# Schedule of the last four attention bodies (projection pieces, head-pair outputs, bias loads), and one shared tile for the sample-query squares

A Trainium2 kernel in raw Bass, reviewed for correctness before it was run.

## The reference

~~~python
import math
import jax, jax.numpy as jnp
from jax import lax
import numpy as np
D_MODEL = 2048
BATCH = 1
SEQ = 256
DEPTH = 1
DEC_BATCH = 1
DEC_SEQ = 32
PAST_LEN = 128
CHUNK = 64
HEAD_DIM = 64
H_A = 12
KV_A = 4
H_IDX = 8
D_IDX = 64
TOPK_MAX = 256
H_B = 10
KV_B = 2
WINDOW = 128
B_PREV = WINDOW // CHUNK
H_C = 10
C_PREV = 8
C_REACH = C_PREV * CHUNK
C_MAX_REL = 256
D_MIX = (H_A + H_B + H_C) * HEAD_DIM
D_FF = 5504
N_BUCKETS = 32
T5_MAX_DIST = 1024
EPS = 1e-6
NEG = -1e30
ATTN_SCALE = HEAD_DIM ** -0.5
IDX_SCALE = (H_IDX * D_IDX) ** -0.5
SPLIT_WIDTHS = (H_A * HEAD_DIM, KV_A * HEAD_DIM, KV_A * HEAD_DIM, H_IDX * D_IDX, D_IDX, H_IDX,
                H_B * HEAD_DIM, KV_B * HEAD_DIM, KV_B * HEAD_DIM,
                H_C * HEAD_DIM, H_C * HEAD_DIM, H_C * HEAD_DIM)
D_IN = sum(SPLIT_WIDTHS)
kernel_name = 'hybrid_streaming_encoder_step'
def rmsnorm(x, g):
    xf = x.astype(jnp.float32)
    y = xf * lax.rsqrt(jnp.mean(xf * xf, axis=-1, keepdims=True) + EPS)
    return (y * g.astype(jnp.float32)).astype(x.dtype)
def swiglu_ffn(x, g, w_gate, w_up, w_down):
    h = rmsnorm(x, g)
    return (jax.nn.silu(h @ w_gate) * (h @ w_up)) @ w_down
def t5_bucket(rel):
    nb = N_BUCKETS // 2
    max_exact = nb // 2
    n = jnp.abs(rel)
    nf = jnp.maximum(n, max_exact).astype(jnp.float32)
    large = max_exact + (jnp.log(nf / max_exact) / math.log(T5_MAX_DIST / max_exact)
                         * (nb - max_exact)).astype(jnp.int32)
    large = jnp.minimum(large, nb - 1)
    return jnp.where(rel > 0, nb, 0) + jnp.where(n < max_exact, n, large)
def t5_bias(rel, table):
    return jnp.moveaxis(table[t5_bucket(rel)], -1, 0)
def clip_bias(rel, table):
    return jnp.moveaxis(table[jnp.clip(rel, -C_MAX_REL, C_MAX_REL) + C_MAX_REL], -1, 0)
def band_rel(n_prev):
    i = jnp.arange(CHUNK)[:, None]
    j = jnp.arange((n_prev + 1) * CHUNK)[None, :]
    return j - n_prev * CHUNK - i
def project(h, w_in, qk_g):
    B, T, _ = h.shape
    z = h @ w_in
    offs = np.cumsum(SPLIT_WIDTHS)[:-1].tolist()
    qa, ka, va, qi, ki, wi, qb, kb, vb, qc, kc, vc = jnp.split(z, offs, axis=-1)
    heads = lambda t, n: t.reshape(B, T, n, HEAD_DIM)
    qa = rmsnorm(heads(qa, H_A), qk_g[0])
    ka = rmsnorm(heads(ka, KV_A), qk_g[1])
    va = heads(va, KV_A)
    qi = qi.reshape(B, T, H_IDX, D_IDX)
    qb = rmsnorm(heads(qb, H_B), qk_g[2])
    kb = rmsnorm(heads(kb, KV_B), qk_g[3])
    vb = heads(vb, KV_B)
    qc = rmsnorm(heads(qc, H_C), qk_g[4])
    kc = rmsnorm(heads(kc, H_C), qk_g[5])
    vc = heads(vc, H_C)
    return qa, ka, va, qi, ki, wi, qb, kb, vb, qc, kc, vc
def attend(q, k, v, bias, mask, sinks):
    B, T, H, _ = q.shape
    KVH = k.shape[2]
    G = H // KVH
    qg = q.reshape(B, T, KVH, G, HEAD_DIM)
    s = jnp.einsum('btkgd,blkd->bkgtl', qg, k).astype(jnp.float32) * ATTN_SCALE
    s = s + bias.astype(jnp.float32).reshape(KVH, G, T, -1)
    if mask is not None:
        s = jnp.where(mask, s, NEG)
    if sinks is None:
        p = jax.nn.softmax(s, axis=-1)
    else:
        sk = sinks.astype(jnp.float32).reshape(KVH, G, 1, 1)
        m = jnp.maximum(jnp.max(s, axis=-1, keepdims=True), sk)
        e = jnp.exp(s - m)
        p = e / (jnp.sum(e, axis=-1, keepdims=True) + jnp.exp(sk - m))
    o = jnp.einsum('bkgtl,blkd->btkgd', p.astype(v.dtype), v)
    return o.reshape(B, T, H, HEAD_DIM)
def band_attention(q, k, v, n_prev, bias, sinks):
    B, S, H, _ = q.shape
    NC = S // CHUNK
    band = (n_prev + 1) * CHUNK
    pad = n_prev * CHUNK
    kp = jnp.pad(k, ((0, 0), (pad, 0), (0, 0), (0, 0)))
    vp = jnp.pad(v, ((0, 0), (pad, 0), (0, 0), (0, 0)))
    qc = jnp.moveaxis(q.reshape(B, NC, CHUNK, H, HEAD_DIM), 1, 0)
    def one(args):
        c, qb = args
        kb = lax.dynamic_slice_in_dim(kp, c * CHUNK, band, axis=1)
        vb = lax.dynamic_slice_in_dim(vp, c * CHUNK, band, axis=1)
        valid = jnp.arange(band) >= pad - c * CHUNK
        return attend(qb, kb, vb, bias, valid[None, None, None, None, :], sinks)
    out = lax.map(one, (jnp.arange(NC), qc))
    return jnp.moveaxis(out, 0, 1).reshape(B, S, H, HEAD_DIM)
def index_scores(qi, ki, wi):
    s = jax.nn.relu(jnp.einsum('bthd,bsd->bths', qi, ki).astype(jnp.float32))
    return jnp.einsum('bths,bth->bts', s, wi.astype(jnp.float32)) * IDX_SCALE
def sparse_attend(q, k, v, idx, valid, qpos, t5_a):
    B, T, H, _ = q.shape
    G = H // KV_A
    gather = jax.vmap(lambda rows, ii: rows[ii])
    ks = gather(k, idx)
    vs = gather(v, idx)
    qg = q.reshape(B, T, KV_A, G, HEAD_DIM)
    bias = t5_a[t5_bucket(idx - qpos[:, None])]
    bias = bias.reshape(B, T, -1, KV_A, G).transpose(0, 3, 4, 1, 2).astype(jnp.float32)
    s = jnp.einsum('btkgd,btnkd->bkgtn', qg, ks).astype(jnp.float32) * ATTN_SCALE + bias
    s = jnp.where(valid[:, None, None], s, NEG)
    p = jax.nn.softmax(s, axis=-1)
    o = jnp.einsum('bkgtn,btnkd->btkgd', p.astype(v.dtype), vs)
    return o.reshape(B, T, H, HEAD_DIM)
def dsa_prompt(qa, ka, va, qi, ki, wi, t5_a):
    B, S = qa.shape[:2]
    NB = S // CHUNK
    k_sel = min(TOPK_MAX, S // 4)
    kpos = jnp.arange(S)
    to_blocks = lambda t: jnp.moveaxis(t.reshape((B, NB, CHUNK) + t.shape[2:]), 1, 0)
    def one(args):
        c, qb, qib, wib = args
        qpos = c * CHUNK + jnp.arange(CHUNK)
        vis_end = (c + 1) * CHUNK
        sc = jnp.where(kpos < vis_end, index_scores(qib, ki, wib), NEG)
        _, idx = lax.top_k(sc, k_sel)
        return sparse_attend(qb, ka, va, idx, idx < vis_end, qpos, t5_a)
    out = lax.map(one, (jnp.arange(NB), to_blocks(qa), to_blocks(qi), to_blocks(wi)))
    return jnp.moveaxis(out, 0, 1).reshape(B, S, H_A, HEAD_DIM)
def dsa_sample(qa, ka, va, qi, ki, wi, t5_a, past_len):
    T = qa.shape[1]
    k_sel = min(TOPK_MAX, ka.shape[1] // 4)
    _, idx = lax.top_k(index_scores(qi, ki, wi), k_sel)
    valid = jnp.ones(idx.shape, dtype=bool)
    return sparse_attend(qa, ka, va, idx, valid, past_len + jnp.arange(T), t5_a)
def mixer_prompt(h, w_in, w_out, qk_g, sinks, c_table, t5_table):
    B, S, _ = h.shape
    qa, ka, va, qi, ki, wi, qb, kb, vb, qc, kc, vc = project(h, w_in, qk_g)
    oa = dsa_prompt(qa, ka, va, qi, ki, wi, t5_table[:, :H_A])
    ob = band_attention(qb, kb, vb, B_PREV, t5_bias(band_rel(B_PREV), t5_table[:, H_A:]), sinks)
    oc = band_attention(qc, kc, vc, C_PREV, clip_bias(band_rel(C_PREV), c_table), None)
    o = jnp.concatenate([oa.reshape(B, S, -1), ob.reshape(B, S, -1), oc.reshape(B, S, -1)], axis=-1) @ w_out
    state = (ka, va, ki, kb[:, -WINDOW:], vb[:, -WINDOW:], kc[:, -C_REACH:], vc[:, -C_REACH:])
    return o, state
def mixer_sample(h, c_ak, c_av, c_aki, c_bk, c_bv, c_ck, c_cv, w_in, w_out, qk_g, sinks, c_table, t5_table):
    B, T, _ = h.shape
    past_len = c_ak.shape[1]
    qa, ka, va, qi, ki, wi, qb, kb, vb, qc, kc, vc = project(h, w_in, qk_g)
    ka_all = jnp.concatenate([c_ak, ka], axis=1)
    va_all = jnp.concatenate([c_av, va], axis=1)
    ki_all = jnp.concatenate([c_aki, ki], axis=1)
    oa = dsa_sample(qa, ka_all, va_all, qi, ki_all, wi, t5_table[:, :H_A], past_len)
    n_b = c_bk.shape[1]
    kb_all = jnp.concatenate([c_bk, kb], axis=1)
    vb_all = jnp.concatenate([c_bv, vb], axis=1)
    rel_b = jnp.arange(n_b + T)[None, :] - n_b - jnp.arange(T)[:, None]
    ob = attend(qb, kb_all, vb_all, t5_bias(rel_b, t5_table[:, H_A:]), None, sinks)
    n_c = c_ck.shape[1]
    kc_all = jnp.concatenate([c_ck, kc], axis=1)
    vc_all = jnp.concatenate([c_cv, vc], axis=1)
    rel_c = jnp.arange(n_c + T)[None, :] - n_c - jnp.arange(T)[:, None]
    oc = attend(qc, kc_all, vc_all, clip_bias(rel_c, c_table), None, None)
    o = jnp.concatenate([oa.reshape(B, T, -1), ob.reshape(B, T, -1), oc.reshape(B, T, -1)], axis=-1) @ w_out
    state = (ka, va, ki, kb_all[:, -n_b:], vb_all[:, -n_b:], kc_all[:, -n_c:], vc_all[:, -n_c:])
    return o, state
def setup_inputs(seed: int = 0) -> dict:
    key = jax.random.key(seed)
    ks = jax.random.split(key, 20)
    nrm = lambda k, shape, s: jax.random.normal(k, shape, jnp.float32) * s
    n_b = min(WINDOW, PAST_LEN)
    n_c = min(C_REACH, PAST_LEN)
    return {
        'x_prompt': nrm(ks[0], (BATCH, SEQ, D_MODEL), 1.0),
        'x_sample': nrm(ks[1], (DEC_BATCH, DEC_SEQ, D_MODEL), 1.0),
        'cache_a_k': nrm(ks[2], (DEPTH, DEC_BATCH, PAST_LEN, KV_A, HEAD_DIM), 1.0),
        'cache_a_v': nrm(ks[3], (DEPTH, DEC_BATCH, PAST_LEN, KV_A, HEAD_DIM), 1.0),
        'cache_a_kidx': nrm(ks[4], (DEPTH, DEC_BATCH, PAST_LEN, D_IDX), 1.0),
        'cache_b_k': nrm(ks[5], (DEPTH, DEC_BATCH, n_b, KV_B, HEAD_DIM), 1.0),
        'cache_b_v': nrm(ks[6], (DEPTH, DEC_BATCH, n_b, KV_B, HEAD_DIM), 1.0),
        'cache_c_k': nrm(ks[7], (DEPTH, DEC_BATCH, n_c, H_C, HEAD_DIM), 1.0),
        'cache_c_v': nrm(ks[8], (DEPTH, DEC_BATCH, n_c, H_C, HEAD_DIM), 1.0),
        'w_in': nrm(ks[9], (DEPTH, D_MODEL, D_IN), D_MODEL ** -0.5),
        'w_out': nrm(ks[10], (DEPTH, D_MIX, D_MODEL), D_MIX ** -0.5),
        'qk_norm': 1.0 + nrm(ks[11], (DEPTH, 6, HEAD_DIM), 0.01),
        'sinks': nrm(ks[12], (DEPTH, H_B), 0.5),
        'c_rel_bias': nrm(ks[13], (DEPTH, 2 * C_MAX_REL + 1, H_C), 0.1),
        't5_rel_bias': nrm(ks[14], (N_BUCKETS, H_A + H_B), 0.1),
        'norm_gains': 1.0 + nrm(ks[15], (DEPTH, 3, D_MODEL), 0.01),
        'w_ffn_gate': nrm(ks[16], (DEPTH, 2, D_MODEL, D_FF), D_MODEL ** -0.5),
        'w_ffn_up': nrm(ks[17], (DEPTH, 2, D_MODEL, D_FF), D_MODEL ** -0.5),
        'w_ffn_down': nrm(ks[18], (DEPTH, 2, D_FF, D_MODEL), D_FF ** -0.5),
    }
def reference(x_prompt, x_sample, cache_a_k, cache_a_v, cache_a_kidx, cache_b_k, cache_b_v, cache_c_k, cache_c_v,
              w_in, w_out, qk_norm, sinks, c_rel_bias, t5_rel_bias, norm_gains, w_ffn_gate, w_ffn_up, w_ffn_down):
    xp = x_prompt
    xs = x_sample
    p_states = []
    s_states = []
    for l in range(DEPTH):
        lw = (w_in[l], w_out[l], qk_norm[l], sinks[l], c_rel_bias[l], t5_rel_bias)
        ffn1 = (norm_gains[l, 0], w_ffn_gate[l, 0], w_ffn_up[l, 0], w_ffn_down[l, 0])
        ffn2 = (norm_gains[l, 2], w_ffn_gate[l, 1], w_ffn_up[l, 1], w_ffn_down[l, 1])
        xp = xp + 0.5 * swiglu_ffn(xp, *ffn1)
        xs = xs + 0.5 * swiglu_ffn(xs, *ffn1)
        op, sp = mixer_prompt(rmsnorm(xp, norm_gains[l, 1]), *lw)
        os_, ss = mixer_sample(rmsnorm(xs, norm_gains[l, 1]), cache_a_k[l], cache_a_v[l], cache_a_kidx[l],
                               cache_b_k[l], cache_b_v[l], cache_c_k[l], cache_c_v[l], *lw)
        xp = xp + op
        xs = xs + os_
        xp = xp + 0.5 * swiglu_ffn(xp, *ffn2)
        xs = xs + 0.5 * swiglu_ffn(xs, *ffn2)
        p_states.append(sp)
        s_states.append(ss)
    p_ak, p_av, p_aki, p_bk, p_bv, p_ck, p_cv = [jnp.stack(t, axis=0) for t in zip(*p_states)]
    s_ak, s_av, s_aki, s_bk, s_bv, s_ck, s_cv = [jnp.stack(t, axis=0) for t in zip(*s_states)]
    return (xp, xs, p_ak, p_av, p_aki, p_bk, p_bv, p_ck, p_cv, s_ak, s_av, s_aki, s_bk, s_bv, s_ck, s_cv)
_drawn_inputs = setup_inputs
def setup_inputs(seed=0):
    import zlib
    import numpy as np
    out = dict(_drawn_inputs(seed))
    spreads = {}
    factors = {'qk_norm': 5.254, 'sinks': 8.0, 'c_rel_bias': 7.729, 't5_rel_bias': 4.903}
    for name, (base, spread) in spreads.items():
        noise = np.random.default_rng([zlib.crc32(name.encode()), seed]).standard_normal(out[name].shape)
        drawn = base * np.exp(spread * noise) if base else spread * noise
        out[name] = __import__('jax').numpy.asarray(drawn.astype(out[name].dtype))
    for name, factor in factors.items():
        out[name] = (out[name] * factor).astype(out[name].dtype)
    return out
~~~

## The kernel before

This version passed the check below.

Parts that the change does not touch are left out, as marked.

~~~python
from contextlib import ExitStack
import numpy as np
import concourse.bass as bass
from concourse import mybir
ALU = mybir.AluOpType
ACT = mybir.ActivationFunctionType
AX_X = mybir.AxisListType.X
F32 = mybir.dt.float32
F32R = mybir.dt.float32r
P = 128
HD = 64
CHUNK = 64
H_A, KV_A, H_IDX, H_B, KV_B, H_C = 12, 4, 8, 10, 2, 10
T5_BUCKETS, T5_MAX_DIST, C_MAX_REL = 32, 1024, 256
EPS = 1e-6
NEG = -1e30
TAKEN = -3e38
ATTN_SCALE = HD ** -0.5
IDX_SCALE = (H_IDX * HD) ** -0.5
VEC = 3 * P
def t5_onehot():
    nb = T5_BUCKETS // 2
# ... lines 23 to 81 left out
def encoder_step(nc, x, cak, cav, caki, cbk, cbv, cck, ccv, w_in, w_out, qk_norm, sinks, c_bias, t5_bias,
                 w_gate, w_up, w_down, onehot,
                 yt, pak, pav, paki, pbk, pbv, pck, pcv, sak, sav, saki, sbk, sbv, sck, scv):
    T_P, T_S = pav.shape[2], sav.shape[2]
    D = w_out.shape[0]
    PAST = cav.shape[2]
    D_FF = w_gate.shape[1]
    NT = T_P + T_S
    DT, FT = D // P, D_FF // P
    assert T_P == 2 * P and T_S == 32 and PAST == P and w_out.shape[1:] == (16, P)
    assert cbv.shape[2] == P and ccv.shape[2] == P
    C_ROW = c_bias.shape[1]
    K_P, K_S = T_P // 4, (PAST + T_S) // 4
# ... lines 95 to 97 left out
    with ctx:
        def sb(name, shape, dt=F32, scope=ctx):
            return scope.enter_context(nc.sbuf_tensor(name, shape, dt))
        def sem(name):
            return ctx.enter_context(nc.semaphore(name))
# ... lines 103 to 113 left out
        APART = 144
        TILE = 2 * APART
# ... lines 116 to 138 left out
        KEYS = T_P + PAST + T_S
# ... lines 140 to 145 left out
        WIDE = T_P + P
# ... lines 147 to 194 left out
        psum = [ctx.enter_context(nc.psum_tensor(f"bank{b}", [P, 512], F32)) for b in range(8)]
# ... lines 196 to 200 left out
        vec_dram = nc.dram_tensor("bias_vectors", (H_A + H_B, VEC), F32, kind="Internal").ap()
# ... lines 202 to 282 left out
        FIRST = [(0, slice(0, 2)), (0, slice(2, 4)), (1, slice(0, 4)), (0, slice(4, 8)), (1, slice(4, 8)),
# ... lines 284 to 292 left out
        TOK = [slice(P, 2 * P), slice(0, P), slice(T_P, NT)]
        FULL = [slice(P, 2 * P), slice(0, P), slice(T_P, WIDE)]
        ROWS = [P, P, T_S]
        NKEY = [T_P, P, PAST + T_S]
        UNITS = 5
        PAIR_OF, ROWS_OF = (0, 0, 1, 1, None), (0, 1, 0, 1, 2)
        S_COL = 8
        S_OUT = [slice(NT, NT + T_S), slice(T_P, NT)]
# ... lines 301 to 303 left out
        CONSTS = 2
        PADS = 7
        IN_STRIP = {"prep": 0, "cb": 11, "a": 31}
# ... lines 307 to 338 left out
        PREP_ITEMS = {
# ... lines 340 to 363 left out
        PREP_MISC = range(1 + 1, at)
        def misc_bank(m):
            return bank_o if isinstance(m, int) and m in PREP_MISC and m % 2 == 0 else bank_m
        KEY_NORMS = len(norm_no)
# ... lines 368 to 370 left out
        MISC_END = MISC_A1 + 2 * 2 + 1
        VOUT_PREP, KOUT_PREP = len(vout_no), len(kout_no)
# ... lines 373 to 378 left out
        PAIR_TILE = {"c": 11, "b": 6}
# ... lines 380 to 391 left out
        def run_sums(v):
# ... lines 393 to 396 left out
            return MISC_A0 + 1 + (body - 5) * 2 + p, body, p
        def run_tile(body, p):
            return (PAIR_TILE["b"] if p else PAIR_TILE["c"]) + 4 if body == 4 else body - 5 + 3 * p
        def run_strip(x):
# ... lines 401 to 403 left out
        def wo_bank(j, s):
            return (bank_m, bank_s[1])[s] if isinstance(j, int) and j == 1 else None
        def split_no(ph, j, s, half):
            if ph.name == "wo" and isinstance(j, int) and j == 1:
                return strip_no(ph, 1, 0) * 2 + (1 + s + 2 * half)
# ... lines 409 to 418 left out
        def _(sp):
# ... lines 420 to 439 left out
            for ph in phases:
# ... lines 441 to 472 left out
                else:
# ... lines 474 to 476 left out
                    for half in range(2):
                        for s in range(2):
                            sp.wait_ge(lo_rdy, split_no(ph, 1, s, half))
                            dst, src = pieces(ph, 2, s)[1 - half]
                            sp.dma_start(dst, src).then_inc((ld_half if half == 0 else ld_wo)[s], 16)
                    with sp.Fori(3, ph.strips // 2) as j:
                        for s in range(2):
# ... lines 484 to 491 left out
        def _(pe):
# ... lines 493 to 503 left out
            def strip(ph, j, s, rhs, when=None, part=(0, None)):
# ... lines 505 to 523 left out
                if b == ph.tiles:
                    mm.then_inc(used, 1)
            def h_rhs(k):
                return h_hi[:, k, :, :], h_lo[:, k, :, :]
# ... lines 528 to 536 left out
            def x_norm(index):
                pe.wait_ge(acc_rdy, DT * (index + 1))
                misc_begin([0, 1, MISC_END][index])
                pe.matmul(bank_m[:, 0:NT], mean_d[:, :], sumsq[:, :], start=True, stop=True).then_inc(m_done, 1)
            def head_sum(m, q):
                pe.wait_ge(sq_rdy, q + 1)
                misc_begin(m)
                pe.matmul(misc_bank(m)[:, 0:NT], mean_hd[:, :], sq[:, :], start=True, stop=True).then_inc(m_done, 1)
            def set_sums(m, squares_done, keys, pairs):
                pe.wait_ge(set_sq, squares_done)
                misc_begin(m)
                if keys:
                    pe.matmul(misc_bank(m)[:, 0:NT], mean_hd[:, :].bitcast(F32R), key_hi, start=True, stop=False)
                    pe.matmul(misc_bank(m)[:, 0:NT], mean_hd[:, :].bitcast(F32R), key_lo, start=False, stop=True)
                for p in pairs:
                    for r in range(2):
                        c = NT + scale_col(p, r)
                        mm = pe.matmul(misc_bank(m)[:, c:c + 2], sq_wide[1 + p][:, FULL[r]], mean_hd2[:, :], start=True, stop=True)
                if pairs[-1] == 1:
                    for p in range(2):
                        c = NT + S_COL
                        mm = pe.matmul(misc_bank(m)[:, c:c + 2], sq_wide[1 + p][:, FULL[2]], mean_any[:, :], start=(p == 0), stop=(p == 1))
                mm.then_inc(m_done, 1)
            def turn_rows(m, tile, width=T_S):
                misc_begin(m)
                for t in range(2):
                    pe.transpose(misc_bank(m)[:, t * P:(t + 1) * P], tile[:, t * P:(t + 1) * P], ident[:, :])
                pe.transpose(misc_bank(m)[0:width, 2 * P:3 * P], tile[:, T_P:T_P + width], ident[:, :]).then_inc(m_done, 1)
            def scores(U, u, q, kt):
                b, r = u % 2, ROWS_OF[u]
                if b == 0 and not (isinstance(U, int) and U + u < 1):
                    pe.wait_ge(s_add, U + u)
                if r == 2:
                    for p in range(2):
                        mm = pe.matmul(bank_s[0][:, 0:NKEY[r]], q[p][:, FULL[r]], kt[p][:, KEY0[r]:KEY0[r] + NKEY[r]],
                                       start=(p == 0), stop=(p == 1))
                else:
                    p = PAIR_OF[u]
                    for c in range(2):
                        half = slice(c * HD, (c + 1) * HD)
                        mm = pe.matmul(bank_s[c][:, b * T_P:b * T_P + NKEY[r]], q[p][half, FULL[r]],
                                       kt[p][half, KEY0[r]:KEY0[r] + NKEY[r]], start=True, stop=True)
                mm.then_inc(qk_done, 1)
            def turn_p(U, u, slot):
                b, r = u % 2, ROWS_OF[u]
# ... lines 582 to 587 left out
                else:
                    for c in range(2):
                        for kc in range(NKEY[r] // P):
                            o = (c * (NKEY[r] // P) + kc) * P
                            mm = pe.transpose(bank_t[b][:, o:o + P], s_buf[slot][:, c, kc * P:(kc + 1) * P], ident[:, :])
                mm.then_inc(t_done, 1)
            def out_v(U, u, pr, v):
                r = ROWS_OF[u]
                pe.wait_ge(c_done, U + (u + 1))
                if r == 0 and not (u == 0 and isinstance(pr, int) and pr < 1):
                    pe.wait_ge(olo_rdy, pr + PAIR_OF[u])
                cols = [slice(c * HD, (c + 1) * HD) for c in range(2)]
                if r < 2:
# ... lines 601 to 606 left out
                else:
                    for p in range(2):
                        for kc in range(2):
                            for c in range(2):
                                at = T_S * (2 * p + c)
                                mm = pe.matmul(bank_o[c * HD:(c + 1) * HD, S_OUT[p]], v[p][:, 2 + kc, cols[c]],
                                               p_t[2][:, kc, at:at + T_S], start=(kc == 0), stop=(kc == 1))
                mm.then_inc(pv_done, 1)
            def attention(body, turn, piece, sums):
                U, pr = body * UNITS, body * 2
                kt, v = [kt_c, kt_b], [v_c, v_b]
# ... lines 618 to 654 left out
            def last_bodies():
                order = [11, 12, 13, 14, 15, 8, 9, 10, 6, 7, 0, 3, 1, 4, 2, 5]
                def wo(j, s, first, last):
# ... lines 658 to 661 left out
                            pe.wait_ge(evac, strip_no(ph, 0, s) + 1)
                        elif bank is None:
                            pe.wait_ge(evac, n - 1)
                        elif s == 0:
                            pe.wait_ge(m_free, MISC_END)
                        else:
                            pe.wait_ge(s_add, 8 * UNITS)
                        pe.wait_ge(lo_rdy, split_no(ph, j, s, 0))
                    def when(k):
                        if k == order[8]:
                            pe.wait_ge(lo_rdy, split_no(ph, j, s, 1))
                    mm = products(ph, j, s, o_rhs, ks, n, order[0], order[-1], when, bank)
                    if last == 16:
                        mm.then_inc(used, 1)
                    return mm
                def piece(v):
                    j, k = divmod(v, 3)
                    if v < 9:
                        a, b = (0, 11, 22, 32)[k:k + 2]
                        for s in range(2):
                            lo, hi = max(a - 16 * s, 0), min(b - 16 * s, 16)
                            if lo < hi:
                                strip(phase["a"], j, s, h_rhs, part=(lo, hi))
                    elif v == 9:
                        pe.wait_ge(olo_rdy, 10)
                        wo(0, 0, 0, 8).then_inc(part_used, 1)
                    elif v == 10:
                        wo(0, 1, 0, 8).then_inc(part_used, 1)
                    elif v == 11:
                        pe.wait_ge(olo_rdy, 12)
                        wo(0, 0, 8, 12)
                        wo(0, 1, 8, 12)
                    elif v == 12:
                        pe.wait_ge(olo_rdy, 14)
                        wo(0, 0, 12, 14)
                        wo(0, 1, 12, 14)
                        wo(1, 0, 0, 5)
                    else:
                        wo(1, 0, 5, 8).then_inc(part_used, 1)
                def sc(g):
                    body, u = 4 + g // UNITS, g % UNITS
                    if ROWS_OF[u] == 0:
                        pe.wait_ge(qn_rdy, body * 2 + (PAIR_OF[u] + 1))
                    if g == 0:
                        pe.wait_ge(qk_rdy, body + (KEY_NORMS + 1))
                    if g == 4:
                        pe.wait_ge(kc_rdy, body + 1)
                    if u == 4:
                        pe.wait_ge(qs_rdy, body * 2 + 2)
                    scores(body * UNITS, u, q_wide, (kt_c, kt_b) if body == 4 else [kt_a[:, p, :] for p in range(2)])
                def tp(g):
                    turn_p(RUN0 + g // UNITS * UNITS, g % UNITS, s_slot(RUN0, g))
                def pv(g):
                    body, u = 4 + g // UNITS, g % UNITS
                    if g == 0:
                        pe.wait_ge(m_free, MISC_A0 + 1)
                    if g == 4:
                        pe.wait_ge(vc_ld, body * 16 + 16)
                    out_v(body * UNITS, u, body * 2, (v_c, v_b) if body == 4 else [v_a[:, :, p * P:(p + 1) * P] for p in range(2)])
                for v in range(14):
                    piece(v)
                    if v == 0:
                        pe.wait_ge(evac, phase["a"].n0)
                        turn_rows(MISC_A0, z_v_wide, P)
                    for g in run_scored(v):
                        sc(g)
                    for g in run_outputs(v):
                        pv(g)
                    for g in run_scored(v - 1):
                        tp(g)
                    if run_sums(v):
                        m, body, p = run_sums(v)
                        set_sums(m, a_squares(body, p), False, (p,))
                wo(1, 1, 0, 3)
                pe.wait_ge(olo_rdy, 16)
                wo(0, 0, 14, 16)
                wo(0, 1, 14, 16)
                wo(1, 1, 3, 8).then_inc(part_used, 1)
                wo(1, 0, 8, 16)
                wo(1, 1, 8, 16)
                wo(2, 0, 0, 16)
                wo(2, 1, 0, 16)
# ... lines 744 to 746 left out
            def prep_items(step):
                for it in PREP_ITEMS.get(step, []):
# ... lines 749 to 756 left out
                    elif it[0] == "w":
                        misc_begin(misc_no[it])
                        pe.wait_ge(evac, phase["prep"].n0 + 5)
                        for t, (a, b) in enumerate(((0, P), (P, 2 * P), (2 * P, NT))):
                            mm = pe.transpose(misc_bank(misc_no[it])[0:b - a, t * H_IDX:(t + 1) * H_IDX], zw[:, a:b], ident[HD:HD + H_IDX, HD:HD + H_IDX])
                        mm.then_inc(m_done, 1)
                    elif it[0] == "i":
                        u = it[1]
# ... lines 765 to 768 left out
                        for c in range(2):
                            half = slice(c * HD, (c + 1) * HD)
                            mm = pe.matmul(psum[2 + u % 2 * 2 + c][0:ROWS[r], 0:NKEY[r]],
                                           z_prep[half, 4 + t, TOK[r]], kt_i[half, KEY0[r]:KEY0[r] + NKEY[r]],
                                           start=True, stop=True)
                        mm.then_inc(iq_done, 1)
            def keep_warm(count):
                for _ in range(count):
                    pe.matmul(bank_m[:, :], warm[:, 0:P], warm, start=True, stop=True)
            def t5_vectors():
                pe.wait_ge(t5_in, 32)
                pe.matmul(bank_o[0:H_A + H_B, 0:VEC], t5_rows[:, :], hot[:, :], start=True, stop=True).then_inc(t5_done, 1)
            def first_pair(ph):
                for i, (s, ks) in enumerate(FIRST):
# ... lines 783 to 792 left out
                    if ks.stop == DT:
                        mm.then_inc(used, 1)
            pe.wait_ge(warm_rdy, 1)
            keep_warm(10)
# ... lines 797 to 871 left out
        def _(act):
            act.dma_start(t5_rows[:, :], t5_bias).then_inc(t5_in, 16)
            act.dma_start(hot[:, :], onehot).then_inc(t5_in, 16)
            def split(at, halves=(0, 1)):
                if at is None:
                    return
                ph, j, s = at
                n = strip_no(ph, j, s)
                if 0 in halves:
# ... lines 881 to 886 left out
                    if ph.name == "wo" and isinstance(j, int) and j in (1, 2):
                        act.wait_ge(part_used, 2 * j + (s - 1))
                    elif not (isinstance(n, int) and n < 2):
                        act.wait_ge(used, n - 1)
# ... lines 891 to 901 left out
            def h_tile(index, j):
                H = j + DT * index
# ... lines 904 to 917 left out
            def deviation(m, q):
                act.wait_ge(m_done, m + 1)
                if not (isinstance(q, int) and q == 0):
                    act.wait_ge(rinv_rdy, q)
                act.activation(sd[:, 0:NT], misc_bank(m)[:, 0:NT], ACT.Sqrt, bias=eps[:, :]).then_inc(m_free, 1)
            def set_deviation(m, b, keys, pairs):
                act.wait_ge(m_done, m + 1)
# ... lines 925 to 933 left out
                c0, c1 = (NT + c for c in scale_cols(pairs))
                act.activation(sd[:, 0 if keys else c0:c1], misc_bank(m)[:, 0 if keys else c0:c1], ACT.Sqrt, bias=eps[:, :]).then_inc(m_free, 1)
            def place_v(m, v, cols):
                act.wait_ge(m_done, m + 1)
                act.activation(v[:, 0:2, cols], misc_bank(m)[:, 0:2 * P].rearrange("p (t c) -> p t c", t=2), ACT.Copy)
                act.activation(v[0:T_S, 3, cols], misc_bank(m)[0:T_S, 2 * P:3 * P], ACT.Copy).then_inc(m_free, 1)
            def exps(U, u, sink, sign=1.0):
                b, r = u % 2, ROWS_OF[u]
# ... lines 942 to 951 left out
            def copy_t(U, u):
# ... lines 953 to 964 left out
                a.then_inc(c_done, 1)
            def out_hi(U, p, tiles):
                act.wait_ge(pv_done, U + (UNITS if p else 2))
                if p == 0:
# ... lines 969 to 973 left out
            def prep_items(step):
                for it in PREP_ITEMS.get(step, []):
# ... lines 976 to 984 left out
                    elif it[0] == "w":
                        act.wait_ge(m_done, misc_no[it] + 1)
                        act.activation(w_tok[:, 0:2, :], misc_bank(misc_no[it])[:, 0:2 * H_IDX].rearrange("p (t c) -> p t c", t=2), ACT.Copy)
                        act.activation(w_tok[0:T_S, 2, :], misc_bank(misc_no[it])[0:T_S, 2 * H_IDX:3 * H_IDX], ACT.Copy).then_inc(m_free, 1)
                    elif it[0] == "i":
                        u = it[1]
# ... lines 991 to 998 left out
            def attention_pairs(body, turn, splits, tiles, sums):
                U = body * UNITS
# ... lines 1001 to 1019 left out
                    split(splits[j])
                out_hi(U, 1, tiles)
            def last_bodies():
                for v in range(14):
                    j, k = divmod(v, 3)
                    if v == 0:
                        act.wait_ge(v_out, 4 * 32 + VOUT_PREP * 32)
                        act.wait_ge(pv_done, RUN0)
                        place_v(MISC_A0, v_c, slice(0, P))
                    elif k == 0 and j < 4:
                        split(run_strip(2 * j + 1), (1,))
                    scored = run_scored(v)
                    U = (j + 4) * UNITS
                    if scored:
                        exps(U, scored[0] % UNITS, v in (1, 2), 1.0 if v < 3 else -1.0)
                    if j >= 1 and k < 2:
                        out_hi((j + 3) * UNITS, k, [run_tile(j + 3, p) for p in range(2)])
                    for g in run_scored(v - 1):
                        copy_t(RUN0 + g // UNITS * UNITS, g % UNITS)
                    if len(scored) == 2:
                        exps(U, scored[1] % UNITS, v in (1, 2), 1.0 if v < 3 else -1.0)
                    if (v == 0 or k == 1 and 0 < j < 3):
                        split(run_strip(2 * j + 2), (0,))
                        split(run_strip(2 * j + 2), (1,))
                    if k == 1 and j < 3:
                        split(run_strip(2 * j + 3), (0,))
                    elif j == 3 and k:
                        split((phase["wo"], 1, k - 1), (0,))
                    if run_sums(v):
                        m, body, p = run_sums(v)
                        set_deviation(m, body, False, (p,))
            def first_piece(i):
                s, k = FIRST[i]
# ... lines 1053 to 1061 left out
                if s == 0:
                    for t in range(k.start + 1, k.stop):
                        h_upper(0, t)
            def x_squares(half):
                k = slice(8 * half, 8 * half + 8)
                act.activation(x_sq[:, k, :], xT[:, k, :], ACT.Square).then_inc(x_sq_rdy, 1)
# ... lines 1068 to 1072 left out
            for ph in phases:
                if ph.name == "up":
                    F0 = sum(p.more["size"] for p in phases[:phases.index(ph)] if p.name == "up")
                    def body(j, ph=ph, F0=F0):
                        F = j + F0
# ... lines 1078 to 1164 left out
        def _(dve):
            steps = [0]
            def link(ins):
                steps[0] += 1
                ins.then_inc(dve_link, 1)
                dve.wait_ge(dve_link, steps[0])
            def split(at, halves=(0, 1)):
                if at is None:
                    return
                ph, j, s = at
                n = strip_no(ph, j, s)
                for half in halves:
                    k = half_tiles(ph, half)
                    b = buf(ph, s)
                    if isinstance(n, int) and n == 2 and half == 0:
# ... lines 1180 to 1182 left out
                        k = slice(4, 8)
                    dve.wait_ge(hi_rdy, split_no(ph, j, s, half))
                    dve.tensor_tensor(w_lo[b][:, k, :], raw_tile(ph, j, s)[:, k, :], w_hi[b][:, k, :].bitcast(F32), ALU.subtract)\
                       .then_inc(lo_rdy, 1)
            def h_tile(index, j):
                H = j + DT * index
# ... lines 1189 to 1192 left out
                dve.scalar_tensor_tensor(h_lo[:, j, :, :], two_rows(xT[:, j, :]), g_cols[:, bass.ds(j + index * DT, 1)],
                                         h_hi[:, j, :, :].bitcast(F32), ALU.mult, ALU.subtract).then_inc(hlo_rdy, 1)
            def x_norm(index, n):
                m = [0, 1, MISC_END][index]
# ... lines 1197 to 1200 left out
                dve.wait_ge(rstd_rdy, index + 1)
            def read(n, b, dst, rows=slice(0, P), cols=slice(0, NT)):
                dve.wait_ge(used, n + 1)
                return dve.tensor_tensor(dst, (early_bank(n) or bank_w[b])[rows, cols], rstd[rows, cols], ALU.mult)
# ... lines 1205 to 1228 left out
            def smax(kind, body, u):
                U = body * UNITS
# ... lines 1231 to 1267 left out
                else:
# ... lines 1269 to 1272 left out
                    dve.wait_ge(mx_raw, c0 + 1)
                    dve.tensor_tensor(nmax[b][rows, heads], nmax[b][rows, heads], ns, ALU.min).then_inc(mx_raw, 1)
                    dve.wait_ge(mx_raw, c0 + 2)
                    dve.tensor_tensor(snk[b][rows, heads], nmax[b][rows, heads], ns, ALU.subtract).then_inc(mx_rdy, 1)
            def inverse(kind, body, u):
                b, r, p = u % 2, ROWS_OF[u], PAIR_OF[u]
# ... lines 1279 to 1281 left out
                if kind == "cb" and p != 0:
                    rows = slice(HD, P) if r == 2 else slice(0, P)
                    dve.tensor_tensor(esum[b][rows, heads], esum[b][rows, heads], esnk[b][rows, heads], ALU.add).then_inc(sum_sunk, 1)
                    dve.wait_ge(sum_sunk, body * 3 + (r + 1))
                dve.reciprocal(einv[b][:, heads], esum[b][:, heads]).then_inc(r_rdy, 1)
# ... lines 1287 to 1290 left out
                ins.then_inc(p_rdy, 1)
            def out_lo(body, p, tiles):
                def part(tile, i, cols):
                    return dve.tensor_tensor(o_lo[:, tile, :, i], two_rows(bank_o[:, cols]), o_hi[:, tile, :, i].bitcast(F32), ALU.subtract)
# ... lines 1295 to 1297 left out
                else:
                    part(tiles[1], slice(0, NT // 2), slice(0, NT))
                    ins = part(tiles[0], slice(T_P // 2, NT // 2), S_OUT[0])
                ins.then_inc(olo_rdy, 1)
            def attention_pairs(body, splits, reads, tiles, sums, late):
                for j in range(4):
# ... lines 1304 to 1317 left out
            def last_bodies():
                dve.wait_ge(mask_rdy, 3)
                def unit(g):
                    return ("cb" if g < UNITS else "a"), 4 + g // UNITS, g % UNITS
                def part(x, half):
                    split(run_strip(x), (half,))
                def scales(m, p, body):
# ... lines 1325 to 1328 left out
                for v in range(12):
# ... lines 1330 to 1342 left out
                        whole(j, k - 1)
                    inverse(*units[0])
                    if k == 0 and j:
                        part(2 * j + 1, 1)
                    if k < 2:
                        inverse(*units[1])
                    if v == 0:
                        part(2, 0)
                    elif v == 1:
                        part(2, 1)
                    elif k == 1 and j < 3:
                        part(2 * j + 2, 0)
                    elif k == 2 and j < 3:
                        part(2 * j + 3, 0)
                    elif k:
                        split((phase["wo"], 1, k - 1), (0,))
                for p in range(2):
                    out_lo(7, p, [run_tile(7, q) for q in range(2)])
            def prep_items(step):
                for it in PREP_ITEMS.get(step, []):
                    if it[0] == "n":
                        finish(it[1], misc_no[it], norm_no[it])
                    elif it[0] == "s":
                        set_inverses(misc_no[it], 0, True, (0, 1))
                    elif it[0] == "i":
                        u = it[1]
                        r, t = idx_units[u]
                        m, n = ROWS[r], NKEY[r]
                        dve.wait_ge(irelu, u + 1)
                        if u == 0:
                            dve.wait_ge(m_free, misc_no[("w",)] + 1)
                        for c in range(2):
                            w = w_tok[0:m, [1, 0, 2][r], 2 * t + c:2 * t + c + 1]
# ... lines 1376 to 1409 left out
            def first_piece(i):
                s, k = FIRST[i]
                def lower(t):
                    dve.wait_ge(hhi_rdy, t + 1)
                    dve.scalar_tensor_tensor(h_lo[:, t, :, :], two_rows(xT[:, t, :]), g_cols[:, t:t + 1], h_hi[:, t, :, :].bitcast(F32),
                                             ALU.mult, ALU.subtract).then_inc(hlo_rdy, 1)
                if s == 0:
                    lower(k.start)
# ... lines 1418 to 1445 left out
            for ph in phases:
                if ph.name == "up":
                    F0 = sum(p.more["size"] for p in phases[:phases.index(ph)] if p.name == "up")
                    def body(j, ph=ph, F0=F0):
                        F = j + F0
# ... lines 1451 to 1480 left out
                        if later:
                            dve.wait_ge(gul_rdy, F)
                            dve.wait_ge(guh_rdy, F)
                        dve.tensor_tensor(gu[:, :], g_sig[:, :], u_act[:, :], ALU.mult).then_inc(gu_rdy, 1)
                        if not later:
                            place_others()
# ... lines 1487 to 1593 left out
        def _(pool):
# ... lines 1595 to 1599 left out
            for pad in (z_v_wide[:, NT:WIDE], q_wide[0][:, T_P:WIDE], q_wide[1][:, T_P:WIDE], p_t[2][:, 1, :],
                        v_a[:, 3, :], v_b[:, 3, :], v_c[:, 3, :]):
                pool.memset(pad, 0.0).then_inc(pads_rdy, 1)
            def settled():
                pool.sem_inc(pool_passed, 1)
            pool.wait_ge(hlo_rdy, DT)
# ... lines 1606 to 1621 left out
            win_s = {"c": [sample_windows(c_bias.tensor, C_ROW - VEC + c * C_ROW, 2 * C_ROW, 5) for c in range(2)],
                     "b": [sample_windows(vec_dram.tensor, (H_A + 5 * c) * VEC, VEC, 5) for c in range(2)],
                     "a0": [sample_windows(vec_dram.tensor, 3 * c * VEC, VEC, 3) for c in range(2)],
                     "a1": [sample_windows(vec_dram.tensor, (6 + 3 * c) * VEC, VEC, 3) for c in range(2)]}
            def load_sample_bias(kinds, at, body):
                if not (isinstance(body, int) and body == 0):
                    pool.wait_ge(s_add, body * UNITS)
                    settled()
                for p in range(2):
                    for c in range(2):
                        first = T_S * (2 * p + c)
                        pool.dma_start(bias_s[first:first + T_S, :], win_s[kinds[p]][c][at]).then_inc(bias_s_ld, 16)
            def load_bias(kind, at, p, body):
                if not (isinstance(body, int) and body == 0):
                    pool.wait_ge(s_add, body * UNITS + (2 * p - 3))
                    settled()
                pool.dma_start(bias_rev[p][:, :, :], win[kind][at]).then_inc(bias_ld[p], 16)
                if kind in "bc":
                    pool.wait_ge(bias_ld[p], body * 16 + 16)
# ... lines 1641 to 1654 left out
            def place_q(b, p, n_done, number, gain):
                z = z_q[p]
                square(z, b, p, n_done, number)
                if not (isinstance(b, int) and b == 0):
                    pool.wait_ge(qk_done, b * UNITS + (2 * p - 3))
                    settled()
                pool.tensor_scalar(q_wide[p][:, 0:T_P], z[:, 0:T_P], qk_cols[:, gain:gain + 1], ATTN_SCALE, ALU.mult, ALU.mult).then_inc(qn_rdy, 1)
                pool.wait_ge(qn_rdy, b * 2 + (p + 1))
                settled()
# ... lines 1664 to 1679 left out
            def key_squares(b, n_done):
                pool.wait_ge(evac, n_done)
                settled()
                pool.tensor_tensor(sq_set[0], z_k[:, :], z_k[:, :], ALU.mult).then_inc(key_sq, 1)
                pool.wait_ge(key_sq, b * 2 + 1)
                settled()
                pool.tensor_copy(key_hi, sq_set[0]).then_inc(key_sq, 1)
                pool.wait_ge(key_sq, b * 2 + 2)
                settled()
                pool.tensor_tensor(key_lo, sq_set[0], key_hi.bitcast(F32), ALU.subtract).then_inc(set_sq, 1)
                pool.wait_ge(set_sq, set_squares(b, 0))
                settled()
            def square(z, b, p, n_done, number):
                pool.wait_ge(evac, n_done)
                settled()
                pool.tensor_tensor(sq_wide[1 + p][:, 0:T_P], z[:, 0:T_P], z[:, 0:T_P], ALU.mult).then_inc(q_step, 1)
                for c in range(2):
                    pool.wait_ge(q_step, b * 6 + (2 * p + 1 + c))
                    settled()
                    rows, cols = sample_place(p, c)
                    ins = pool.tensor_tensor(sq_wide[1 + p][rows, cols], z[rows, T_P:NT], z[rows, T_P:NT], ALU.mult)
                    if c == 0:
                        ins.then_inc(q_step, 1)
                ins.then_inc(set_sq, 1)
                pool.wait_ge(set_sq, number)
                settled()
            def store_v(m, v, cols, prompt, sample, first):
                pool.wait_ge(m_free, m + 1)
                settled()
                pool.dma_start(prompt.rearrange("(t p) c -> p t c", p=P), v[:, first:2, cols]).then_inc(v_out, 16)
                pool.dma_start(sample, v[0:T_S, 3, cols]).then_inc(v_out, 16)
            def store_k(kt, prompt, sample, first):
                pool.dma_start(prompt, kt[:, first:T_P]).then_inc(k_out, 16)
                pool.dma_start(sample, kt[:, T_P + PAST:KEYS]).then_inc(k_out, 16)
            flat = lambda x: x[0, 0].rearrange("t h d -> t (h d)")
            def store_c(m, i):
# ... lines 1716 to 1719 left out
                store_k(kt_c, pck[cols, :], sck[cols, P - T_S:P], 0)
            prep = next(p for p in phases if p.name == "prep")
            pool.wait_ge(evac, prep.n0 + 1)
            load_bias("c", 0, 0, 0)
            load_bias("b", 0, 1, 0)
            load_sample_bias(("c", "b"), 0, 0)
            place_c_cache(0)
            cb = next(p for p in phases if p.name == "cb")
            a_ph = next(p for p in phases if p.name == "a")
            for step in range(5, 15):
                if step == 12:
                    key_squares(0, cb.n0 + 1)
                if step == 13:
                    pool.wait_ge(iq_done, 12)
                    settled()
                    for p in range(2):
                        pool.memset(sq_wide[1 + p][:, FULL[2]], 0.0).then_inc(sq_clear, 1)
                        pool.wait_ge(sq_clear, p + 1)
                        settled()
                    place_q(0, 0, cb.n0 + 2, set_squares(0, 1), 4)
                if step == 14:
                    place_q(0, 1, cb.n0 + 3, set_squares(0, 2), 2)
                    place_sample_q(0, (4, 2))
                for it in PREP_ITEMS[step]:
                    if it[0] == "v":
                        store_v(misc_no[it], *v_place(it[1]))
                    if it[0] == "k":
                        if it[1] == "ki":
                            pool.wait_ge(evac, prep.n0 + 5)
                        else:
                            pool.wait_ge(qk_rdy, norm_no[("n", it[1])] + 1)
                        settled()
                        store_k(*k_place(it[1]))
            def attend(body, nxt, at, turn, project):
                U, b = body * UNITS, body + 1
                if project == "cb":
                    key_squares(b, b * 4 + (cb.n0 + 1))
                if turn is not None:
                    store_c(turn, body)
                if nxt:
                    load_bias(nxt[0], at, 0, b)
                if project == "cb":
                    place_q(b, 0, b * 4 + (cb.n0 + 2), set_squares(b, 1), 4)
                    place_q(b, 1, b * 4 + (cb.n0 + 3), set_squares(b, 2), 2)
                elif project == "a":
                    place_q(b, 0, b * 2 + (a_ph.n0 - 10 + 1), a_squares(b, 0), 0)
                if project == "a":
                    place_q(b, 1, b * 2 + (a_ph.n0 - 10 + 2), a_squares(b, 1), 0)
                place_sample_q(b, (4, 2) if project == "cb" else (0, 0))
                if nxt:
                    load_bias(nxt[1], at, 1, b)
                    load_sample_bias(nxt, at, b)
                if nxt and nxt[0] == "c":
                    pool.wait_ge(pv_done, U + UNITS)
                    settled()
                    place_c_cache(at)
            attend(0, ("c", "b"), 1, MISC_CB0, "cb")
            with pool.Fori(1, 4) as i:
                attend(i, ("c", "b"), i + 1, i * MISC_CB + MISC_CB0, "cb")
            attend(4, ("a0", "a1"), 0, MISC_A0, "a")
            with pool.Fori(5, 7) as i:
                attend(i, ("a0", "a1"), i - 4, None, "a")
            pool.wait_ge(misc_out, 64)
            pool.wait_ge(v_out, 32 * (VOUT_PREP + 5))
            pool.wait_ge(k_out, 32 * (KOUT_PREP + 5))
_INS = ["x_prompt", "x_sample", "cache_a_k", "cache_a_v", "cache_a_kidx", "cache_b_k", "cache_b_v", "cache_c_k", "cache_c_v",
        "w_in", "w_out", "qk_norm", "sinks", "c_rel_bias", "t5_rel_bias", "norm_gains", "w_ffn_gate", "w_ffn_up", "w_ffn_down"]
def kernel(**inputs):
# ... lines 1788 to 1791 left out
    def add_input(name, a):
        a = np.ascontiguousarray(a)
        arrays[f"in_{name}"] = a
        args.append(nc.dram_tensor(f"in_{name}", a.shape, mybir.dt.from_np(a.dtype), kind="ExternalInput").ap())
# ... lines 1796 to 1820 left out
    args.append(nc.dram_tensor("out_y", (width, seq + dec), F32, kind="ExternalOutput").ap())
    for i, (t, h, d) in enumerate(outs):
        args.append(nc.dram_tensor(f"out_{i}", (h * d, t) if i in keys else (depth, batch, t, h, d), F32, kind="ExternalOutput").ap())
# ... lines 1824 to 1833 left out
~~~

## The change

The last attention bodies interleave projection matmuls with scores. Each projection piece is now cut in two, so from step 1 on the scores go out after half a piece and the vector and scalar engines get their work sooner. The first head pair of the last body is evacuated one step earlier, and the second pair's bias is requested before the second query tile is placed. All sample-query squares now go into `sq_wide[2]`, which saves a clear and an accumulating matmul for each sum.

~~~diff
--- before.py
+++ after.py
@@ -552,11 +552,10 @@
                     for r in range(2):
                         c = NT + scale_col(p, r)
                         mm = pe.matmul(misc_bank(m)[:, c:c + 2], sq_wide[1 + p][:, FULL[r]], mean_hd2[:, :], start=True, stop=True)
                 if pairs[-1] == 1:
-                    for p in range(2):
-                        c = NT + S_COL
-                        mm = pe.matmul(misc_bank(m)[:, c:c + 2], sq_wide[1 + p][:, FULL[2]], mean_any[:, :], start=(p == 0), stop=(p == 1))
+                    c = NT + S_COL
+                    mm = pe.matmul(misc_bank(m)[:, c:c + 2], sq_wide[2][:, FULL[2]], mean_any[:, :], start=True, stop=True)
                 mm.then_inc(m_done, 1)
             def turn_rows(m, tile, width=T_S):
                 misc_begin(m)
                 for t in range(2):
@@ -673,31 +672,33 @@
                     mm = products(ph, j, s, o_rhs, ks, n, order[0], order[-1], when, bank)
                     if last == 16:
                         mm.then_inc(used, 1)
                     return mm
-                def piece(v):
+                def piece(v, half):
                     j, k = divmod(v, 3)
                     if v < 9:
-                        a, b = (0, 11, 22, 32)[k:k + 2]
+                        a, b = (0, 5, 11, 16, 22, 27, 32)[2 * k + half:2 * k + half + 2]
                         for s in range(2):
                             lo, hi = max(a - 16 * s, 0), min(b - 16 * s, 16)
                             if lo < hi:
                                 strip(phase["a"], j, s, h_rhs, part=(lo, hi))
-                    elif v == 9:
-                        pe.wait_ge(olo_rdy, 10)
-                        wo(0, 0, 0, 8).then_inc(part_used, 1)
-                    elif v == 10:
-                        wo(0, 1, 0, 8).then_inc(part_used, 1)
+                    elif v < 11:
+                        if v == 9 and not half:
+                            pe.wait_ge(olo_rdy, 10)
+                        mm = wo(0, v - 9, 4 * half, 4 * half + 4)
+                        if half:
+                            mm.then_inc(part_used, 1)
                     elif v == 11:
-                        pe.wait_ge(olo_rdy, 12)
-                        wo(0, 0, 8, 12)
-                        wo(0, 1, 8, 12)
-                    elif v == 12:
+                        if not half:
+                            pe.wait_ge(olo_rdy, 12)
+                        wo(0, half, 8, 12)
+                    elif v == 12 and not half:
                         pe.wait_ge(olo_rdy, 14)
                         wo(0, 0, 12, 14)
                         wo(0, 1, 12, 14)
+                    elif v == 12:
                         wo(1, 0, 0, 5)
-                    else:
+                    elif not half:
                         wo(1, 0, 5, 8).then_inc(part_used, 1)
                 def sc(g):
                     body, u = 4 + g // UNITS, g % UNITS
                     if ROWS_OF[u] == 0:
@@ -718,14 +719,17 @@
                     if g == 4:
                         pe.wait_ge(vc_ld, body * 16 + 16)
                     out_v(body * UNITS, u, body * 2, (v_c, v_b) if body == 4 else [v_a[:, :, p * P:(p + 1) * P] for p in range(2)])
                 for v in range(14):
-                    piece(v)
+                    piece(v, 0)
                     if v == 0:
+                        piece(v, 1)
                         pe.wait_ge(evac, phase["a"].n0)
                         turn_rows(MISC_A0, z_v_wide, P)
                     for g in run_scored(v):
                         sc(g)
+                    if v:
+                        piece(v, 1)
                     for g in run_outputs(v):
                         pv(g)
                     for g in run_scored(v - 1):
                         tp(g)
@@ -1031,10 +1035,12 @@
                     scored = run_scored(v)
                     U = (j + 4) * UNITS
                     if scored:
                         exps(U, scored[0] % UNITS, v in (1, 2), 1.0 if v < 3 else -1.0)
-                    if j >= 1 and k < 2:
+                    if j >= 1 and k < 2 and v != 12:
                         out_hi((j + 3) * UNITS, k, [run_tile(j + 3, p) for p in range(2)])
+                    if v == 11:
+                        out_hi(7 * UNITS, 0, [run_tile(7, p) for p in range(2)])
                     for g in run_scored(v - 1):
                         copy_t(RUN0 + g // UNITS * UNITS, g % UNITS)
                     if len(scored) == 2:
                         exps(U, scored[1] % UNITS, v in (1, 2), 1.0 if v < 3 else -1.0)
@@ -1354,11 +1360,12 @@
                         part(2 * j + 2, 0)
                     elif k == 2 and j < 3:
                         part(2 * j + 3, 0)
                     elif k:
+                        if k == 2:
+                            out_lo(7, 0, [run_tile(7, q) for q in range(2)])
                         split((phase["wo"], 1, k - 1), (0,))
-                for p in range(2):
-                    out_lo(7, p, [run_tile(7, q) for q in range(2)])
+                out_lo(7, 1, [run_tile(7, q) for q in range(2)])
             def prep_items(step):
                 for it in PREP_ITEMS.get(step, []):
                     if it[0] == "n":
                         finish(it[1], misc_no[it], norm_no[it])
@@ -1696,9 +1703,9 @@
                 for c in range(2):
                     pool.wait_ge(q_step, b * 6 + (2 * p + 1 + c))
                     settled()
                     rows, cols = sample_place(p, c)
-                    ins = pool.tensor_tensor(sq_wide[1 + p][rows, cols], z[rows, T_P:NT], z[rows, T_P:NT], ALU.mult)
+                    ins = pool.tensor_tensor(sq_wide[2][rows, cols], z[rows, T_P:NT], z[rows, T_P:NT], ALU.mult)
                     if c == 0:
                         ins.then_inc(q_step, 1)
                 ins.then_inc(set_sq, 1)
                 pool.wait_ge(set_sq, number)
@@ -1731,12 +1738,11 @@
                     key_squares(0, cb.n0 + 1)
                 if step == 13:
                     pool.wait_ge(iq_done, 12)
                     settled()
-                    for p in range(2):
-                        pool.memset(sq_wide[1 + p][:, FULL[2]], 0.0).then_inc(sq_clear, 1)
-                        pool.wait_ge(sq_clear, p + 1)
-                        settled()
+                    pool.memset(sq_wide[2][:, FULL[2]], 0.0).then_inc(sq_clear, 1)
+                    pool.wait_ge(sq_clear, 1)
+                    settled()
                     place_q(0, 0, cb.n0 + 2, set_squares(0, 1), 4)
                 if step == 14:
                     place_q(0, 1, cb.n0 + 3, set_squares(0, 2), 2)
                     place_sample_q(0, (4, 2))
@@ -1763,12 +1769,14 @@
                     place_q(b, 1, b * 4 + (cb.n0 + 3), set_squares(b, 2), 2)
                 elif project == "a":
                     place_q(b, 0, b * 2 + (a_ph.n0 - 10 + 1), a_squares(b, 0), 0)
                 if project == "a":
+                    load_bias(nxt[1], at, 1, b)
                     place_q(b, 1, b * 2 + (a_ph.n0 - 10 + 2), a_squares(b, 1), 0)
                 place_sample_q(b, (4, 2) if project == "cb" else (0, 0))
                 if nxt:
-                    load_bias(nxt[1], at, 1, b)
+                    if project == "cb":
+                        load_bias(nxt[1], at, 1, b)
                     load_sample_bias(nxt, at, b)
                 if nxt and nxt[0] == "c":
                     pool.wait_ge(pv_done, U + UNITS)
                     settled()
~~~

## The check

The check is the build for the chip, then a run in the instruction-level simulator with its race detector on. The run must end, and the outputs must be finite and agree with the reference within bounds. The ways it can end:

A. it passes
B. a data race: two accesses to the same memory (SBUF, PSUM or DRAM) that nothing orders, a PSUM bank conflict among them
C. a semaphore race: a wait that different increments can meet, or an increment or clear that is not ordered with a wait and can change what the wait sees
D. deadlock or hang: instructions wait on each other for ever, whether the build finds the cycle, the simulator stops, or the run times out
E. NaN or inf turns up in an output or on the way
F. wrong values: finite, but they differ from the reference by more than the check allows
G. a read of memory that was never written or still holds another tile's data, or an access out of bounds
H. the build refuses the kernel: no space, an operand or instruction that the hardware rules do not allow, or a check of the builder such as low-precision accumulation
I. the chip stops the program with an error

## The review, before the run

**Sample squares, values.** `square` now writes `sq_wide[2][rows, cols]` for both p. The old sum added both tiles into one column, and the sample `scores` accumulate `q[p][:, FULL[2]]` over p. Both work only if `sample_place(p, c)` gives four disjoint 32-column blocks. One tile therefore holds all four, and a single `start=True, stop=True` matmul gives the same sum. The remaining memset covers all 128 rows of `FULL[2]`, so nothing unwritten is read. `sq_wide[1]` is now read only through `FULL[0]` and `FULL[1]`, which are columns 0 to 255. The one visible wait on `sq_clear` drops to 1, matching one increment.

**Sample squares, order.** Pool's p=0 write for body b+1 now lands in the tile that the p=1 sums of body b read. The old p=0 write hit `sq_wide[1]`, which that same group also read, so the hazard is not new. The write waits for `evac` of strip (j+1,0). PE finishes that strip at step 3j+4, and body b's p=1 sums must come by 3j+3, because u=2 and u=3 are scored at 3j+4. For the reads, PE waits on `set_sq` for p=1, which Pool raises after both placements.

**Half pieces.** The cuts 0,5,11,16,22,27,32 give strip 0 (0,5),(5,11),(11,16) and strip 1 (0,6),(6,11),(11,16). There is no gap or overlap, and only the part ending at 16 raises `used`. Tile 8, where the second half of the weights is presumably awaited, is inside (5,11) and (6,11). For `wo`, steps 9 and 10 cover 0–4 and 4–8, and `part_used` rises once, on the second half. Step 11 gives each strip 8–12. Step 12 gives 12–14 of both strips, then `wo(1, 0, 0, 5)`. Step 13 runs only with `not half`.

**Could scores now wait on a later half piece?** `sc` waits on `s_add`, `qn_rdy`, `qk_rdy`, `kc_rdy` and `qs_rdy`. Body 5's queries come from strips finished by step 2, and its scores start at step 3. None of these needs the second half of the same step. PE's order among scores, outputs, transposes and sums is unchanged, so slot and bank reuse resting on it still holds.

**Earlier output of body 7.** ACT at step 11 waits `pv_done` 37. The 14 steps imply outputs of u=0,1 two steps after their scores, so PE does body 7's u=0,1 at step 11. Those need `c_done` 36 and 37 (copies at ACT step 10) and `olo_rdy` 14 (body 6). Neither follows the new `out_hi`. DVE's `out_lo(7, 0)` comes after `inverse` of u=4 and raises `olo_rdy` to 15. PE waits for 15 before u=2 rewrites `bank_o`, so no engine reads that bank during a write. `v != 12` removes the old call, and step 13 still does p=1. The total remains 16. The DVE split of `wo` strip (1,1) follows, and PE needs it only after step 13.

**Bias load.** `load_bias(..., 1, b)` waits `s_add` 5b−1, the fourth unit of body b−1, so DVE has finished with `bias_rev[1]`. Body b−1's own bias was loaded one `attend` earlier and its squares are done, so Pool cannot block itself. For b=5 the count is 24, reached at DVE step 1, before strip (0,1) is evacuated at step 2. `"a1" in "bc"` is false, so no load wait follows. "cb" bodies keep the old place, and each body still loads once.

**Numerics.** Contraction order and precision are unchanged, apart from dropping an added zero.

**Least trust.** The hidden parts of `strip`, `run_outputs` and DVE's `last_bodies` deserve the least trust. A cycle at step 11 between `out_hi`, `out_lo` and PE would be the likeliest failure. The visible counts show none.

Chances: A 86%, B 4%, C 1%, D 5%, E 1%, F 1%, G 1%, H 1%, I 0%.

Forecast: A

## The result

The version passed the check. It also gave the right result on a Trainium2 chip.

## Which parts matter

Each of these was run through the same check:

- the change without its part at lines 1700 to 1738 (from `ins = pool.tensor_tensor(sq_wide[1 + p][rows, cols], z[rows, T_P:NT], `) of the kernel before: gave wrong values ("output 0 (1, 256, 2048): relative error 1.286e-05 (under 2e-2 is asked for); farthest at (0, 210, 1909): 2.4971461296081543 for 2.4969775676727295 / output 1 (1, 32, 2048): relative error 1.147e-01 (under 2e-2 is asked for); farthest at (0, 8, 822): 2.664051055908203 for 1.3419326543807983 / output 2 (1, 1, 256, 4, 64): relative error 2.234e-06 (under 2e-2 is asked for); farthest at (0, 0, 72, 3, 8): 16.61432456970215 for 16.614444732666016")

## Why

**The shared squares tile.** Two edits have to agree. PE now sums one tile, `sq_wide[2][:, FULL[2]], mean_any[:, :], start=True, stop=True`, and Pool writes both pairs there with `ins = pool.tensor_tensor(sq_wide[2][rows, cols], ...)`.

The run without the Pool part decides this. It kept `sq_wide[1 + p]` and both memsets, while PE read only tile 2. Pair 0's sample columns in tile 2 then held nothing but the memset's zeros, so their mean square was 0 and the deviation was only the root of the `eps` bias. Those scores were over-scaled but finite. Output 1, the sample output, came out with "relative error 1.147e-01 (under 2e-2 is asked for)", while output 0 stayed at 1.286e-05. That fits a fault confined to sample queries.

One tile is enough because the blocks of the two pairs do not overlap. `sample_place` is left out, but `first = T_S * (2 * p + c)` shows the matching layout for the bias: four blocks of 32 rows in 128, one row for each query column of `FULL[2]`. Zeros elsewhere come from the remaining memset, ordered by `pool.wait_ge(sq_clear, 1)`, which matches its single increment. `sq_wide[1]` is no longer cleared in `FULL[2]`, and in the code shown PE reads it only through `FULL[0]` and `FULL[1]`. Clearing tile 1 instead of tile 2 would have left uncleared rows under the sum (not run).

Reuse over bodies is no weaker than before. The old sum for p=1 also read the tile that the next body's p=0 write hits, and the same `pool.wait_ge(evac, n_done)` stood in front of that write.

**Half pieces.** The cuts 0, 5, 11, 16, 22, 27, 32 give strip 0 tiles 0–5, 5–11, 11–16 and strip 1 tiles 0–6, 6–11, 11–16. Only the part that ends at 16 raises `used`. In steps 9 and 10 only the second half raises `part_used`, so ACT's wait `2 * j + (s - 1)` still means eight tiles consumed. An increment on the first half as well would have raised `part_used` to ACT's count for the next `wo` strip while tiles 15, 8, 9 and 10 (`order[4:8]`) were still to be read (not run).

**Body 7's first output.** In step 11 ACT calls `out_hi(7 * UNITS, 0, ...)`, which waits for `pv_done` 37. By the step pattern, PE produces units 0 and 1 of body 7 in that step. Those need `c_done` 36 and 37, which ACT raised in step 10, and `olo_rdy` 14 from body 6. DVE's `out_lo(7, 0, ...)` then makes 15, and PE waits for 15 before unit 2 rewrites `bank_o`. The guard `v != 12` drops the old call, so p=0 is evacuated once.

One step earlier would have hung (not run). In ACT's step, `out_hi` stands before the `copy_t` loop. In step 10 ACT would wait for PE's outputs, and PE's `out_v` would wait for `c_done` 36, which that later `copy_t` raises.

**Bias load.** For project "a", `load_bias(nxt[1], at, 1, b)` waits for `s_add` 5b−1. `place_q(b, 1, ...)`, now behind it, already waits for `qk_done` 5b−1. That wait stands after `square`, however, so the squares and their `set_sq` now also wait for DVE's add of that same unit, whose bias came in the previous `attend`. By the review's step count that add comes before the strip that `square` waits for is evacuated. The other bodies keep the old place through `if project == "cb":`.

**Not settled.** Only the Pool squares part was run separately. `run_outputs`, `run_scored`, `run_sums` and `sample_place` are left out, so the step numbers are inferred. No run shows whether the new order saves time.

## On a chip

This version also gave the right result on a Trainium2 chip, so nothing found in the simulator is contradicted; how many runs were made is not shown. The Trainium skill's PSUM page says that engines touching one bank and quadrant together are not arbitrated but raise an error, and that colliding reads mostly return wrong data, so the handover of `bank_o` on the chip rests on the `pv_done`, `ohi_rdy` and `olo_rdy` waits in the code.

## The review in hindsight

The forecast was right. For the squares the deciding step was "One tile therefore holds all four", together with the check that PE reads `sq_wide[1]` only in `FULL[0]` and `FULL[1]`. The run without the Pool part supports it: when tile 2 does not hold all four blocks, the sample output is wrong.

For the schedule, the deciding step was that `c_done` 36 and 37 come from ACT step 10 and `olo_rdy` 14 from body 6, so "Neither follows the new `out_hi`". That closes the cycle that the review held likeliest. The step numbers came from helpers left out of the text, and the review said so.

The step count in the bias argument was needed. `place_q(b, 1, ...)` waits for `qk_done` 5b−1 after its `square`, so the moved load does hold the squares back until `s_add` 5b−1, and the count shows that this is reached before the strip they need. No real flaw remains.

## What to carry to other kernels

When a change merges two buffers into one, check the writer, the clear and the reader together; here the reader's half alone gave finite but wrong sample outputs while the prompt output stayed correct. Check also that nobody still reads the part that is no longer cleared. When an evacuation or a load moves earlier, list what its wait needs and confirm that none of it is raised later in the same engine's own order, or by another engine that waits for work now queued behind it.
